# A change to a kernel

A Trainium2 kernel in Tile. Each change is traced through the code before it is run; then its result is given, and at the end why.

## The inputs

From the reference program:

~~~python
D_MODEL = 1024
BATCH = 1
SEQ = 2048
DEPTH = 1
HEAD_DIM = 64
N_HEADS = D_MODEL // HEAD_DIM
N_SB_HEADS = N_HEADS // 2
N_CA_HEADS = N_HEADS - N_SB_HEADS
D_SB = N_SB_HEADS * HEAD_DIM
D_CA = N_CA_HEADS * HEAD_DIM
D_IN = 3 * D_SB + 3 * D_CA
D_FF = 4 * D_MODEL
CHUNK = 64
LEFT_CHUNKS = 8
BAND = (LEFT_CHUNKS + 1) * CHUNK
REL_CLIP = 128
N_REL = 2 * REL_CLIP + 1
Q_BLOCK = 128
EPS = 1e-6
NEG_INF = -1e30
kernel_name = "hybrid_stickbreak_chunkrel_adaln_encoder"
_drawn_inputs = setup_inputs
def setup_inputs(seed: int = 0) -> dict:
    key = jax.random.key(seed)
    ks = jax.random.split(key, 16)
    f32 = jnp.float32
    x = jax.random.normal(ks[0], (BATCH, SEQ, D_MODEL), f32)
    c = jax.random.normal(ks[1], (BATCH, D_MODEL), f32)
    g_norm1 = 1.0 + 0.01 * jax.random.normal(ks[2], (DEPTH, D_MODEL), f32)
    w_in = jax.random.normal(ks[3], (DEPTH, D_MODEL, D_IN), f32) * D_MODEL ** -0.5
    g_q = 1.0 + 0.01 * jax.random.normal(ks[4], (DEPTH, HEAD_DIM), f32)
    g_k = 1.0 + 0.01 * jax.random.normal(ks[5], (DEPTH, HEAD_DIM), f32)
    rel_bias = 0.1 * jax.random.normal(ks[6], (DEPTH, N_CA_HEADS, N_REL), f32)
    w_o = jax.random.normal(ks[7], (DEPTH, D_MODEL, D_MODEL), f32) * D_MODEL ** -0.5
    g_norm2 = 1.0 + 0.01 * jax.random.normal(ks[8], (DEPTH, D_MODEL), f32)
    w1 = jax.random.normal(ks[9], (DEPTH, D_MODEL, D_FF), f32) * D_MODEL ** -0.5
    w2 = jax.random.normal(ks[10], (DEPTH, D_FF, D_MODEL), f32) * D_FF ** -0.5
    w_ada = jax.random.normal(ks[11], (DEPTH, D_MODEL, 6 * D_MODEL), f32) * (0.5 * D_MODEL ** -0.5)
    b_ada = 0.01 * jax.random.normal(ks[12], (DEPTH, 6 * D_MODEL), f32)
    return {"x": x, "c": c, "g_norm1": g_norm1, "w_in": w_in, "g_q": g_q, "g_k": g_k,
            "rel_bias": rel_bias, "w_o": w_o, "g_norm2": g_norm2, "w1": w1, "w2": w2,
            "w_ada": w_ada, "b_ada": b_ada}
def setup_inputs(seed=0):
    import zlib
    import numpy as np
    out = dict(_drawn_inputs(seed))
    spreads = {}
    factors = {'g_norm1': 8.0, 'g_q': 8.0, 'g_k': 8.0, 'rel_bias': 8.0, 'g_norm2': 8.0, 'b_ada': 3.443}
    for name, (base, spread) in spreads.items():
        noise = np.random.default_rng([zlib.crc32(name.encode()), seed]).standard_normal(out[name].shape)
        drawn = base * np.exp(spread * noise) if base else spread * noise
        out[name] = __import__('jax').numpy.asarray(drawn.astype(out[name].dtype))
    for name, factor in factors.items():
        out[name] = (out[name] * factor).astype(out[name].dtype)
    return out
~~~

## The kernel

This version passes the check below. Parts that the changes do not touch are left out, as marked.

~~~python
from contextlib import ExitStack
from itertools import product
import concourse.bass as bass
import concourse.tile as tile
from concourse import mybir
from concourse.masks import make_identity
from concourse._compat import with_exitstack
F32 = mybir.dt.float32
F32R = mybir.dt.float32r
BF16 = mybir.dt.bfloat16
AF = mybir.ActivationFunctionType
ALU = mybir.AluOpType
AX = mybir.AxisListType
PSUM = bass.MemoryType.PSUM
DRAM = bass.MemoryType.DRAM
P = 128
S = 2048
D = 1024
HD = 64
NH = 8
DFF = 4096
KT = D // P
TB = 512
NTB = S // TB
CW = 256
# ... lines 26 to 33 left out
class Banks:
    def __init__(self, *homes):
        self.homes = list(homes)
    def tile(self, shape, dtype, tag, name):
        pl, tag, bufs = self.homes.pop(0)
        self.homes.append((pl, tag, bufs))
        return pl.tile(shape, dtype, tag=tag, name=name, bufs=bufs)
class Later:
    def __init__(self):
        self.jobs = []
    def add(self, ticks, job):
        self.jobs.append([ticks, job])
    def tick(self):
        for j in self.jobs:
            j[0] -= 1
        now = [j for j in self.jobs if j[0] <= 0]
        self.jobs = [j for j in self.jobs if j[0] > 0]
        for j in now:
            j[1]()
    def flush(self):
        while self.jobs:
            self.jobs.pop(0)[1]()
@with_exitstack
def encoder_kernel(ctx, tc, xT, c, g1, g2, w_in, w_rest, gqk, bias, w_o, w1, w2, w_ada, b_ada, out):
    nc = tc.nc
    act, dve, pool, sp = nc.scalar, nc.vector, nc.gpsimd, nc.sync
    pe = Ordered(tc, nc.tensor)
    osp = Ordered(tc, nc.sync)
    WIN = 640
    cpool = ctx.enter_context(tc.tile_pool(name="cpool", bufs=1))
    dram = ctx.enter_context(tc.tile_pool(name="dram", bufs=1, space=DRAM))
    rp = ctx.enter_context(tc.tile_pool(name="rp", bufs=2))
    rows = {}
    ring = ctx.enter_context(tc.tile_pool(name="ring", bufs=3))
    padr = ctx.enter_context(tc.tile_pool(name="padr", bufs=1, side="right"))
    padr.tile([P, 56], F32, tag="pad", name="padr")
    pz = ctx.enter_context(tc.tile_pool(name="pz", bufs=4, space=PSUM))
    zb, db = (pz, "z", 4), (pz, "ps", 2)
    dense = Banks(db)
    hx = ctx.enter_context(ExitStack())
    hxp = hx.enter_context(tc.tile_pool(name="hxp", bufs=KT))
    def scratch(name, shape, *counts):
        return {i: dram.tile(shape, F32, name=name + "_".join(map(str, i))) for i in product(*map(range, counts))}
    scr_q = scratch("scr_q", [P, 2, TB], 2, NTB, NH // 2)
    scr_k = scratch("scr_k", [2, P, TB], 2, NTB, NH // 2)
    scr_v = scratch("scr_v", [NH // 2, P, TB // P, 2 * HD], 2, NTB, 2)
    scr_m = scratch("scr_m", [P, 2, TB], NTB, KT)
    scr_x = scratch("scr_x", [P, TB], NTB, KT)
# ... lines 82 to 88 stand in the diff
    vcol = cpool.tile([P, 2, NH // 2, 4 * NTB], F32, name="vcol")[:, 0]
    pool.memset(vcol, 0.0)
    ones = cpool.tile([P, P], F32, name="ones")
    pool.memset(ones, 1.0)
    zero = cpool.tile([P, 1], F32, name="zero")
    pool.memset(zero, 0.0)
    mhalf = cpool.tile([P, 2 * NH], F32, name="mhalf")
# ... lines 96 to 102 left out
    cols = cpool.tile([P, 184], F32, name="cols")
    pool.memset(cols, 0.0)
    small = {t: [cols[:, 8 * (4 * i + j) : 8 * (4 * i + j) + 1] for j in range(4)] for i, t in enumerate(("m0", "m1", "l", "r"))}
# ... lines 106 to 108 left out
    later = Later()
    def split(hi, lo, src, lo_eng=None):
        act.copy(hi, src)
        (lo_eng or dve).tensor_tensor(lo, src, hi.bitcast(F32), op=ALU.subtract)
# ... lines 113 to 119 left out
    def norm_sums(pl, src, tg, eng=None):
        acc = pl.tile([P, TB], F32, tag="nsa", name=f"nsa{tg}")
        for k in range(KT):
            x = src(k)
# ... lines 124 to 126 left out
            sq = pl.tile([P, TB], F32, tag="nsq", name=f"nsq{tg}_{k}")
# ... lines 128 to 130 left out
    def norm_rstd(pl, pp, acc, tg, meanwhile=None):
        pv = pp.tile([P, TB], F32, tag="ps", name=f"pv{tg}")
        for i in range(4):
            pe.matmul(pv[:, i : i + 1], acc[:, i * P : (i + 1) * P], ones[:, 0:1], start=True, stop=True)
        v = pl.tile([P, 4], F32, tag="nv", name=f"nv{tg}")
        dve.tensor_scalar(v, pv[:, 0:4], 1.0 / D, EPS, op0=ALU.mult, op1=ALU.add)
        y = pl.tile([P, 4], F32, tag="ny", name=f"ny{tg}")
        t = pl.tile([P, 4], F32, tag="nt", name=f"nt{tg}")
# ... lines 139 to 141 left out
        dg = pl.tile([P, 4, P], F32, tag="ndg", name=f"ndg{tg}", bufs=1)
# ... lines 143 to 146 left out
    def norm_spread(pp, dg, tg):
        pr = pp.tile([P, TB], F32, tag="ps", name=f"pr{tg}")
        for i in range(4):
            pe.matmul(pr[:, i * P : (i + 1) * P], ones, dg[:, i, :], start=True, stop=True)
        return pr
    def norm_apply(which, x, k, dst, pl, tg):
# ... lines 153 to 156 left out
        split(hi, lo, x)
    def mm3(ps, st_hi, st_lo, mv_hi, mv_lo, first, last, more=False):
        pe.matmul(ps, st_hi, mv_hi, start=first, stop=False, skip_group_check=more)
        pe.matmul(ps, st_hi, mv_lo, start=False, stop=False, skip_group_check=more)
        pe.matmul(ps, st_lo, mv_hi, start=False, stop=last, skip_group_check=more)
    def store_qk(kind, ca, ps, st, pair, tb, g=None):
        if g is None:
            split(st[:, 0, :], st[:, 1, :], ps)
        else:
            act.activation(st[:, 0, :], ps, AF.Copy, scale=g)
            dve.scalar_tensor_tensor(st[:, 1, :], ps, g, st[:, 0, :].bitcast(F32), op0=ALU.mult, op1=ALU.subtract)
        at = (ca, tb, pair)
        sp.dma_start(scr_k[at].rearrange("l d t -> d l t") if kind else scr_q[at], st.bitcast(F32))
    def store_v(ca, ps, pl, hf, tb, t2, nm):
        sv = pl.tile([P, 4, 2, 2, HD], F32R, tag="st", name=f"sv{nm}")
        split(sv[:, :, :, 0, :], sv[:, :, :, 1, :], ps.rearrange("p (t h d) -> p h t d", t=2, d=HD))
        sp.dma_start(
# ... lines 174 to 191 stand in the diff
        stores.append(lambda: sp.dma_start(scr_x[g, n], xr))
    def load_residual(g, n, pl):
        xr = temp(f"xr{g}_{n}") if drain else pl.tile([P, TB], F32, tag="xr", name=f"xr{g}_{n}")
        sp.dma_start(xr, xT[n * P : (n + 1) * P, g * TB : (g + 1) * TB])
        return xr
    CAQK, VALS = (6, 8), (4, 10)
    WT = 9
    pa, er = ctx.enter_context(ExitStack()), ctx.enter_context(ExitStack())
    if True:
        xp = er.enter_context(tc.tile_pool(name="xp", bufs=KT + 2, side="right"))
        adaw = er.enter_context(tc.tile_pool(name="adaw", bufs=4, side="right"))
        hp = er.enter_context(tc.tile_pool(name="hp", bufs=1, side="right"))
# ... lines 204 to 206 left out
        stp = pa.enter_context(tc.tile_pool(name="stp", bufs=6))
# ... lines 208 to 210 left out
        cb = stp.tile([P, D], F32, tag="bg", name="cb", bufs=2)
        cg = stp.tile([P, D], F32, tag="bg", name="cg", bufs=2)
# ... lines 213 to 216 left out
        behind = Later()
        norms = Later()
        def ada(j):
            wa = adaw.tile([P, D], F32, tag="wa", name=f"wa{j}")
            sp.dma_start(wa, w_ada[j * P : (j + 1) * P, :])
            behind.add(4, lambda: ada_column(j, wa))
# ... lines 223 to 225 left out
        raws, wts, free = {}, {}, [WT]
        def load_raw(key, m, q=None):
            p = key[1]
            if p < 4:
                raws[key, 0] = ring.tile([P, KT, CW], F32, tag="r8", name=f"wr{key[0]}_{p}")
                src = w_in[p]
            else:
                raws[key, m] = ring.tile([P, KT // 2, TB], F32, tag="r8", name=f"wr{key[0]}_{p}_{m}")
                src = w_rest[p // 2 - 2][:, m * KT // 2 : (m + 1) * KT // 2, :]
            (q or sp).dma_start(raws[key, m], src)
# ... lines 236 to 240 left out
        def weight_parts(key, m):
# ... lines 242 to 244 left out
            if p < 4:
                src = raws[key, 0][:, 2 * m : 2 * m + 2, :]
                hi, lo = (four(w)[:, :, l, :] for l in range(2))
            else:
                src = raws[key, m // 4][:, m % 4, :]
# ... lines 250 to 261 left out
        def weight_of(key, k):
            if key[1] < 4:
                return [four(wts[key][k // 2])[:, k % 2, l, :] for l in range(2)]
            return wts[key][k][:, 0, :], wts[key][k][:, 1, :]
# ... lines 266 to 275 left out
        def stage(nm):
            return stp.tile([P, 2, TB], F32R, tag="st", name=f"st{nm}")
        def project(key, tb, ht, last):
            f, piece = key
            nm = f"{f}_{piece}_{tb}"
            if piece < 4:
                kind, hf = divmod(piece, 2)
                for n in range(2):
                    ps = pp.tile([P, TB], F32, tag="ps", name=f"pq{nm}_{n}")
                    cl = slice(n * P, (n + 1) * P)
                    if last and n:
                        pump()
                    for k in range(KT):
                        hi, lo = weight_of(key, k)
# ... lines 290 to 294 left out
                    store_qk(kind, 0, ps, stage(f"{nm}_{n}"), hf * 2 + n, tb)
                    yield
                return
            kind, ca = piece // 2 % 3, piece // 6
            qh = []
            for tt in range(4):
                ps = pp.tile([P, TB], F32, tag="ps", name=f"pt{nm}_{tt}")
                tl = slice(tt * P, (tt + 1) * P)
                if last and tt == 3:
                    pump()
                for k in range(KT):
                    mm3(ps, ht[k][:, 0, tl], ht[k][:, 1, tl], *weight_of(key, k), k == 0, k == KT - 1)
                    if last and tt == 3:
                        free[0] += 1
# ... lines 309 to 315 stand in the diff
                    if tt % 2 == 0:
                        svs = [
                            stp.tile([P, NH // 2, 2, 2, HD], F32R, tag="st", name=f"sv{nm}_{tt}_{hf}") for hf in range(2)
                        ]
                    for hf, sv in enumerate(svs):
                        half = ps[:, hf * CW : (hf + 1) * CW].rearrange("p (h d) -> p h d", d=HD)
                        split(sv[:, :, tt % 2, 0, :], sv[:, :, tt % 2, 1, :], half)
                        if tt % 2:
                            sp.dma_start(
                                scr_v[ca, tb, hf][:, :, tt - 1 : tt + 1, :].rearrange("h p t e -> p h (t e)"),
                                sv.rearrange("p h t l d -> p h (t l d)").bitcast(F32),
# ... lines 327 to 329 left out
                sq = np_.tile([P, TB], F32, tag="nsq", name=f"csq{nm}_{tt}")
                act.activation(sq, ps, AF.Square)
                v = np_.tile([P, NH], F32, tag="cv", name=f"cv{nm}_{tt}")
                dve.tensor_reduce(v, sq.rearrange("p (h d) -> p h d", d=HD), axis=AX.X, op=ALU.add)
                dve.tensor_scalar(v, v, 1.0 / HD, EPS, op0=ALU.mult, op1=ALU.add)
                y = np_.tile([P, NH], F32, tag="cy", name=f"cy{nm}_{tt}")
                t = np_.tile([P, NH], F32, tag="ct", name=f"ct{nm}_{tt}")
                rsqrt(y, v, t)
                def scale(tt=tt, ps=ps, y=y):
                    q = stp.tile([P, TB], F32, tag="qh", name=f"qh{nm}_{tt}", bufs=6)
                    qh.append(q)
                    dve.tensor_tensor(
                        q.rearrange("p (h d) -> p h d", d=HD), ps.rearrange("p (h d) -> p h d", d=HD),
                        y.unsqueeze(2).to_broadcast([P, NH, HD]), op=ALU.mult,
                    )
                scales.append([0, scale])
                if tt == 3:
                    def turn(n):
                        pt = pq.tile([P, TB], F32, tag="ps", name=f"px{nm}_{n}")
                        for i in range(4):
                            pe.transpose(pt[:, i * P : (i + 1) * P], qh[i][:, n * P : (n + 1) * P], ident)
                        store_qk(kind, 1, pt, stage(f"{nm}_{n}"), n, tb, gqk_s[:, kind : kind + 1])
# ... lines 352 to 396 stand in the diff
            def rest():
                hi, lo = (stp.tile([P, KT, P], F32R, tag="st", name=f"wo{x}{n}") for x in "hl")
                split(hi, lo, raw)
                for l, w in enumerate((hi, lo)):
                    sp.dma_start(scr_wo[n,][:, l, :, :], w.bitcast(F32))
            behind.add(4, rest)
        def prepare_bias(h):
            b = stp.tile([P, WIN], F32, tag="bg", name=f"b{h}", bufs=2)
            sp.dma_start(b, bias[h])
            def rest():
                pool.memset(b[0:HD, WIN - HD :], NEG)
                pool.memset(b[HD:P, 0:HD], NEG)
# ... lines 409 to 416 stand in the diff
        count = {key: 4 if key[1] < 4 else KT for key in keys}
        def load_raws(*q):
            while loads and len(raws) - sum(len(wts.get(k, ())) >= (4 if k[1] < 4 else 4 * m + 4) for k, m in raws) < 3:
                load_raw(*loads.pop(0), *q)
        def load_x(tb, q=None):
# ... lines 422 to 426 left out
        def start_norm(tb, wait, more):
            tg = f"a{tb}"
            acc = norm_sums(np_, lambda k: xts[tb][k], tg)
            def second():
                dg = norm_rstd(np_, pq, acc, tg)
                def third():
                    r = norm_spread(pq, dg, tg)
                    for k, x in enumerate(xts[tb]):
                        dve.scalar_tensor_tensor(x, x, aff[:, 0, k : k + 1], r, op0=ALU.mult, op1=ALU.mult)
                norms.add(more, third)
            norms.add(wait, second)
        def end_norm(tb, ht):
            hts[tb] = ht
            for k, x in enumerate(xts[tb]):
                b = mod[:, k : k + 1]
                act.activation(ht[k][:, 0, :], x, AF.Identity, bias=b)
                dve.scalar_tensor_tensor(
                    ht[k][:, 1, :], x, b, ht[k][:, 0, :].bitcast(F32), op0=ALU.add, op1=ALU.subtract
                )
        whole = {}
        def h_tile(tb):
            if tb % 2:
                return [hxp.tile([P, 2, TB], F32R, tag="hx", name=f"ht{tb}_{k}") for k in range(KT)]
            whole[tb] = hp.tile([P, KT, 2, TB], F32R, tag="hp", name=f"ht{tb}")
            return [whole[tb][:, k] for k in range(KT)]
        act, dve, pool = (Ordered(tc, e) for e in (act, dve, pool))
        act.activation(cg[:, 0:1], zero, AF.Sigmoid)
        load_x(3, osp)
        osp.dma_start(cb, c.partition_broadcast(P))
        osp.dma_start(bcol, b_ada)
        osp.dma_start(gcol[:, 0, :], g1)
# ... lines 458 to 461 left out
                wraw.append(ring.tile([P, 2, 3, CW], F32, tag="r8", name=f"wf{k}"))
# ... lines 463 to 482 left out
        hts[3] = h_tile(3)
        wide = hp.tile([P, KT, 2, 2, CW], F32R, tag="hp", name="wide")
        w2s = [four(w_tile(f"first_{m}")) for m in range(4)]
        pss = [b.tile([P, TB], F32, tag="ps", name=f"pq{p}_3_{n}") for b, (p, n) in zip((pp, pp, pq) * 2, product(first, range(2)))]
        def first_w(k):
            wr = wraw[k // 2][:, k % 2]
            split(wide[:, k, 0, :, :], wide[:, k, 1, :, :], wr[:, 0:2, :], pool)
            split(w2s[k // 2][:, k % 2, 0], w2s[k // 2][:, k % 2, 1], wr[:, 2, :], pool)
# ... lines 491 to 494 left out
        norm_apply(0, xts[3][0], 0, hts[3], np_, "a3")
# ... lines 496 to 498 left out
        for k in range(KT):
# ... lines 500 to 505 left out
            if k:
                norm_apply(0, xts[3][k], k, hts[3], np_, "a3")
# ... lines 508 to 511 left out
            if k == KT - 3:
                load_raw(*loads.pop(0), osp)
                load_x(2, osp)
# ... lines 515 to 517 left out
            for m, p in enumerate(first):
                hi, lo = [w2s[k // 2][:, k % 2, l] if p == 2 else wide[:, k, l, p] for l in range(2)]
                for n in range(2):
                    cl = slice(n * P, (n + 1) * P)
                    mm3(
                        pss[2 * m + n], hi[:, cl], lo[:, cl], hts[3][k][:, 0, :], hts[3][k][:, 1, :],
# ... lines 524 to 526 left out
        sp = osp
        load_raws()
        for m, p in enumerate(first):
            for n in range(2):
                grp, hf = divmod(p, 2)
# ... lines 532 to 538 stand in the diff
            todo.insert(6 * i + 5, (4.4, lambda i=i: prepare_wo(i)))
        credit = 0.0
        start_norm(2, 2, 2)
        def hook(job, n):
            if (job, n) == ((0, 3, 3), 1):
                dve.tensor_scalar_mul(gqk_s[:, 0:1], gqk_sb[:, 0:1], 0.125)
                dve.tensor_copy(gqk_s[:, 1:2], gqk_sb[:, 1:2])
                for p in range(2):
                    sp.dma_start(scr_w[p,], wide[:, :, :, p, :].bitcast(F32))
            if (job, n) == ((0, 6, 3), 2):
                norms.flush()
# ... lines 550 to 556 stand in the diff
                end_norm(1, h_tile(1))
                load_x(0)
                behind.add(2, lambda: start_norm(0, 3, 2))
            if (job, n) == ((1, 6, 1), 2):
                norms.flush()
                end_norm(0, h_tile(0))
            if (job, n) == ((1, 6, 0), 1):
                sp.dma_start(scr_h, whole[0].bitcast(F32))
        def run_job(n):
            nonlocal credit
            key, t = jobs[n][:2], jobs[n][2]
            last = n + 1 == len(jobs) or jobs[n + 1][:2] != key
            load_raws()
            if last and key != keys[-1]:
                after = keys[keys.index(key) + 1]
                coming.extend((after, m) for m in range(len(wts.get(after, ())), count[after]))
            bank = project(key, t, hts[t], last)
            for b in range(2 if key[1] < 4 else 4):
                hook(jobs[n], b)
                next(bank)
# ... lines 577 to 583 stand in the diff
                    credit -= cost
            for _ in bank:
                pass
            assert not coming
        for n in range(len(jobs) - 1):
            run_job(n)
        for _, job in todo:
            job()
        todo.clear()
        behind.flush()
# ... lines 594 to 596 left out
    if True:
        kp0 = ph.enter_context(tc.tile_pool(name="kp0", bufs=3, side="right"))
        zp = ph.enter_context(tc.tile_pool(name="zp", bufs=4, side="right"))
# ... lines 600 to 602 left out
        ldq = osp
        sp = nc.sync
        held = kp0.tile([P, TB], F32, tag="held", name="held", bufs=1)
# ... lines 606 to 610 left out
        def load_q(ca, h, g):
            q = kp0.tile([P, 2, TB], F32R, tag="q", name=f"q{ca}_{h}_{g}")
            r = (h % 2) * HD
            for dup in range(2):
                ldq.dma_start(q[dup * HD : (dup + 1) * HD, :, :].bitcast(F32), scr_q[ca, g, h // 2][r : r + HD])
            return q
        def load_k(ca, h, tb, n, nm):
            k = (kp1 if ca else kp0).tile([P, n * TB], F32R, tag=f"k{ca}", name=f"k{ca}_{h}_{nm}")
            r = (h % 2) * HD
            for i in range(n):
                for l in range(2):
                    ldq.dma_start(
                        k[l * HD : (l + 1) * HD, i * TB : (i + 1) * TB].bitcast(F32),
                        scr_k[ca, tb + i, h // 2][l, r : r + HD],
                    )
            return k
        def load_v(ca, h, tb, n, nm):
# ... lines 628 to 634 left out
        def finish(u):
            r = (u.h % 2) * HD
            q = HD - r
# ... lines 638 to 640 left out
            act.copy(tmp[r : r + HD, :], u.acc[q : q + HD, :])
            act.copy(o[r : r + HD, :], u.acc[r : r + HD, :])
            if u.h % 2:
                soon.append(lambda: total(u, o, tmp))
        def total(u, o, tmp):
            pool.tensor_tensor(o, o, tmp, op=ALU.add)
            if not u.ca:
                c = vcol[:, u.h // 2, 4 * u.g : 4 * u.g + 4].unsqueeze(2).to_broadcast([P, 4, P])
# ... lines 649 to 651 left out
        def keep(u, o):
            os = op.tile([P, 2, TB], F32R, tag="os", name=f"os{u.nm}", bufs=1)
            split(os[:, 0, :], os[:, 1, :], o, pool)
            q = act if u is units[-1] else sp
            q.dma_start(scr_m[u.g, u.ca * 4 + u.h // 2], os.bitcast(F32))
            if u.ca and u.h == NH - 1 and u.g > 0:
                filler.append(Filler(outproj, u.g))
        pend = {}
        class Unit:
            def __init__(self, h, g, first, last):
                self.h, self.g, self.first, self.last = h, g, first, last
                self.nm = f"{self.ca}_{h}_{g}"
                self.ws = []
                self.wt = {}
            def transposes(self, j):
                kb, q0, q1 = self.blocks[j]
                nm = f"{self.nm}_{kb}"
                wt = pz.tile([P, TB], F32, tag="z", name=f"wt{nm}")
                for qi in range(q0, q1):
                    pe.transpose(wt[:, qi * P : (qi + 1) * P], self.weights(qi, kb), ident)
                self.wt[j] = wt
            def parts(self, j):
                kb, q0, q1 = self.blocks[j]
                nm = f"{self.nm}_{kb}"
                wt = self.wt[j]
# ... lines 677 to 683 stand in the diff
                    pend["acc"] = ppo.tile([P, TB], F32, tag="acc", name=f"acc{self.nm}")
                self.acc = pend["acc"]
                wh, wl, cols, kb = self.wt.pop(j)
                end = self.last and j == len(self.blocks) - 1
                pe.matmul(self.acc[:, cols], self.v[:, kb, :], wh[:, cols], start=self.first and j == 0, stop=False)
                pe.matmul(self.acc[:, cols], self.v[:, kb, :], wl[:, cols], start=False, stop=end)
                if end:
                    soon.append(lambda: finish(self))
        class SB(Unit):
            ca = 0
            def __init__(self, h, g, c):
                self.c = c
                super().__init__(h, g, c == g, c == NTB - 1)
# ... lines 697 to 700 left out
            def load(self):
                if self.first:
                    pend["q"] = load_q(0, self.h, self.g)
                    pend["last"] = [None] * 4
                self.q = pend["q"]
# ... lines 706 to 713 stand in the diff
                c0 = qi * P if self.diag else 0
                n = TB - c0
                self.z = z = pz.tile([P, TB], F32, tag="z", name=f"z{nm}")
                qs = slice(qi * P, (qi + 1) * P)
                pe.matmul(z[:, :n], self.q[:, 0, qs], self.k[:, c0:], start=True, stop=False)
# ... lines 719 to 739 left out
        class CA(Unit):
            ca = 1
            def __init__(self, h, g):
                super().__init__(h, g, True, True)
                self.weight = 0.9 * (1 if g < NTB - 1 else 0.55)
                self.nk = min(2 * TB, S - g * TB)
                order = [3] + [kb for kb in (4, 2, 1, 0, 5, 6, 7) if kb < self.nk // P]
                self.blocks = [(kb, max(0, kb - 4), min(4, kb + 1)) for kb in order]
            def load(self):
# ... lines 749 to 751 left out
                self.bt = op.tile([P, WIN], F32, tag="bias", name=f"bias{h}_{g}", bufs=2)
# ... lines 753 to 809 left out
        RESTS = {"wait": 4, "start": 3}
        resident = {}
        turn = [0]
        class Filler:
            def __init__(self, make, *x):
                self.tiles, self.firsts, self.got = [], [], []
                self.gen = make(self, *x)
                self.src = next(self.gen)
            def weight(self):
                if self.firsts:
                    self.got.append(self.firsts.pop(0)())
            def weights(self):
                while self.firsts:
                    self.weight()
                return self.got
            def fetch(self, n):
                while len(self.tiles) < n:
                    pl = (hx2, hxp, hxp)[turn[0] % 3]
                    turn[0] += 1
                    for k in range(len(self.tiles), len(self.tiles) + KT // 2):
                        t = pl.tile([P, 2, TB], F32R, tag="hx", name=f"fx{turn[0]}_{k}")
                        sp.dma_start(t.bitcast(F32), self.src(k))
                        self.tiles.append(t)
            def ahead(self):
                if self.src:
                    self.fetch(KT // 2)
            def moving(self):
                if self.src:
                    self.fetch(KT)
                return self.tiles
        def fill_qkv(self, tb, ht, pieces):
            def load(piece, i):
                w = ring.tile([P, KT // 2, 2, CW], F32R, tag="r8", name=f"fw{tb}_{piece}_{i}")
# ... lines 843 to 849 left out
            yield "wait" if tb == 0 else "start"
            for n, piece in enumerate(pieces):
                grp, hf = divmod(piece, 2)
                w, nxt = nxt, []
                for j in range(2):
# ... lines 855 to 857 left out
                    ps = dense.tile([P, TB], F32, tag="ps", name=f"p{nm}")
                    last = 0 if grp < 2 else 1
                    for tt in range(last + 1):
                        tl = slice((2 * j + tt) * P, (2 * j + tt + 1) * P)
                        for k in range(KT):
                            if j and tt == last and k in (0, 4):
# ... lines 864 to 868 left out
                            for i, (a, b) in enumerate(((0, 0), (0, 1), (1, 0))):
# ... lines 870 to 873 left out
                                else:
                                    pe.matmul(ps[:, tt * CW : (tt + 1) * CW], ht[k][:, b, tl], wk[:, a, :], **flags)
                                    yield 0.5
                    def keep():
                        if grp < 2:
                            st = fp.tile([P, 2, TB], F32R, tag="st", name=f"st{nm}")
                            store_qk(grp, 0, ps, st, hf * 2 + j, tb)
                        elif grp == 2:
                            late_values(tb, hf, j, ps, nm)
                        else:
                            store_v(grp // 3, ps, fp, hf, tb, j, nm)
# ... lines 885 to 916 stand in the diff
                sp.dma_start(w.bitcast(F32), scr_wo[n,])
                return w
            self.firsts = [lambda n=n: load(n) for n in range(2)]
            yield lambda k: scr_m[g, k]
            mx = self.moving()
            ws = self.weights()
            rx = load_residual(g, 0, xrp)
            yield "wait"
            for n in range(KT):
                w, xr = ws.pop(0), rx
# ... lines 927 to 930 left out
                elif g > 1:
                    yield "weight"
                if n + 1 < KT:
                    rx = load_residual(g, n + 1, xrp)
                else:
                    yield "ahead"
                ps = dense.tile([P, TB], F32, tag="ps", name=f"po{g}_{n}")
                for k in range(KT):
                    for i, (l, m) in enumerate(((0, 0), (0, 1), (1, 0))):
# ... lines 940 to 943 left out
                yield lambda n=n, ps=ps, xr=xr: finish_row(g, n, ps, xr)
        def finish_row(g, n, ps, xr):
            residual(g, n, ps, xr)
            if g < 2 and drain:
                return
            stores.pop()()
            if g < 2:
                return
            def square():
                sq = rows[g] if n == 0 else op.tile([P, TB], F32, tag="otmp", name=f"sq{g}_{n}")
                act.activation(sq, xr, AF.Square)
                if n:
                    soon.append(lambda: add(sq))
            def add(sq):
                pool.tensor_tensor(rows[g], rows[g], sq, op=ALU.add)
                if n == KT - 1:
                    later.add(3, second)
            def second():
                dg = norm_rstd(op, dense, rows[g], f"m{g}")
                later.add(5, lambda: third(dg))
            def third(dg):
                pr = dense.tile([P, TB], F32, tag="ps", name=f"prm{g}")
                for i in range(4):
                    pe.matmul(pr[:, i * P : (i + 1) * P], ones, dg[:, i, :], start=True, stop=True)
                later.add(1, lambda: dve.tensor_copy(rows[g], pr))
# ... lines 969 to 973 left out
        AVLAG = 3
        CAP = 5
        units = []
        for g in range(NTB - 1, -1, -1):
# ... lines 978 to 984 stand in the diff
        rest = 0
        late, soon, first = [], [], []
        def fill(part):
            nonlocal credit, rest, work, weight
            credit = min(credit, CAP) + part * (work - credit) / (weight * 0.95)
            weight -= part
            rest = max(0, rest - 1)
            while credit >= 1 and filler and not rest:
                got = next(filler[0].gen, None)
                if got is None:
                    filler.pop(0)
                elif got == "ahead":
                    for f in filler[1:2]:
                        f.ahead()
                elif got == "weight":
                    for f in filler[1:2]:
                        f.weight()
                elif callable(got):
                    soon.append(got)
                    rest = 1
                elif got in RESTS:
                    rest = RESTS[got]
                else:
                    credit -= got
# ... lines 1009 to 1014 left out
        def load(u):
            need = (10, 11) if u.ca else (2, 3, 0, 1) + ((4, 5) if u.g == 0 else ())
            if u.g < 2:
                while not all((p, u.g) in have for p in need):
                    for job in soon:
                        job()
                    soon.clear()
                    force(filler[0])
# ... lines 1023 to 1029 left out
        run_job(len(jobs) - 1)
        units[0].scores(0)
        behind.flush()
        later.flush()
        pa.close()
        hx2 = hx.enter_context(tc.tile_pool(name="hx2", bufs=KT // 2))
        xrp = hx.enter_context(tc.tile_pool(name="xrp", bufs=3))
        kp1 = ph.enter_context(tc.tile_pool(name="kp1", bufs=3, side="right"))
        op = ph.enter_context(tc.tile_pool(name="op", bufs=2))
        pado = ph.enter_context(tc.tile_pool(name="pado", bufs=1))
        pado.tile([P, 80], F32, tag="pad", name="pado")
# ... lines 1041 to 1046 stand in the diff
                if i // STEPS + AHEAD < len(units):
                    load(units[i // STEPS + AHEAD])
            vi = i - VST
            if vi >= 0 and vi % STEPS == 0 and vi // STEPS < len(units):
                units[vi // STEPS].load_values()
# ... lines 1052 to 1065 left out
            for j in js:
                back.parts(j)
# ... lines 1068 to 1070 left out
            for job in done:
                job()
            while len(late) > AVLAG:
                value(*late.pop(0))
            if i + 1 < len(steps):
                u, st = steps[i + 1]
                u.scores(st)
            fill(front.weight if front else 0.6)
            later.tick()
# ... lines 1080 to 1083 left out
        later.flush()
    sp = osp
    drain.append(True)
# ... lines 1087 to 1093 left out
    if True:
# ... lines 1095 to 1101 left out
        def operand(src, nm, eng=None, dst=None):
# ... lines 1103 to 1108 left out
            return homes[-1].tile(shape, dtype, tag="r8", name=name)
# ... lines 1110 to 1117 left out
            return pp.tile([P, TB], F32, tag="ps", name=f"ps{nm}")
        steps, jobs = [], {}
# ... lines 1120 to 1122 left out
        def norm2(tb, step):
# ... lines 1124 to 1128 left out
            def add(k):
                x = xs.pop(k)
                act.activation(x if k else acc, x, AF.Square)
                if k:
                    dve.tensor_tensor(acc, acc, x, op=ALU.add)
            def second():
                dg = norm_rstd(np2, pp, acc, f"m{tb}")
                def third():
                    pr = bank(f"r{tb}")
# ... lines 1138 to 1146 left out
        def right_blocks(mb, k, home):
# ... lines 1148 to 1158 left out
            def less(nm, a, b):
                column_sum(dve, y[nm], y[a], y[b], ALU.subtract)
# ... lines 1161 to 1193 left out
        class First(Step):
            pair = {}
# ... lines 1196 to 1199 left out
            def prepare(self, home=None):
# ... lines 1201 to 1203 left out
                src = {1: d["11"], 2: d["12"], 4: d["22"]}.get(i)
# ... lines 1205 to 1292 left out
        class Second(Step):
            tiles = frees = 2
            banks, raws, whole = {}, {}, {}
# ... lines 1296 to 1361 left out
        class Mixed(Step):
            parts = {}
# ... lines 1364 to 1375 left out
                    self.w = ring.tile([P, 2, KT, P], F32R, tag="r8", name=f"wo{g}_{n}")
# ... lines 1377 to 1468 left out
                firsts = spare.tile([P, 2, 2, TB], F32R, tag="r8", name="opr")
# ... lines 1470 to 1511 left out
~~~

## The check

Each version is built for the chip and then run in the instruction-level simulator with its race detector on. The run must end, and the outputs must be finite and agree with the reference within bounds. A version can fail by a data race, a semaphore race, a deadlock, NaN or inf, wrong values, a read of memory that it has not written, or a refusal by the build. The simulator fills memory that was never written with NaN and refuses most reads of bytes that still belong to an earlier tile. Tile gives a tile its slot at its first write; tiles of one tag take their slots in the order in which the code first writes them, while other ready work may be reordered; a deadlock over slots is found when the kernel is built.

## Change 1, to the kernel above

~~~diff
--- before.py
+++ after.py
@@ -82,7 +82,7 @@
     scr_w = scratch("scr_w", [P, KT, 2, CW], 12)
     scr_wo = scratch("scr_wo", [P, 2, KT, P], KT)
     scr_b = scratch("scr_b", [P, WIN], NH)
-    scr_f = dram.tile([4 * NTB + 1, NH * HD, 1], F32, name="scr_f")
+    scr_r = dram.tile([S + P, NH * HD], F32, name="scr_r")
     scr_h = dram.tile([P, KT, 2, TB], F32, name="scr_h")
     ident = cpool.tile([P, P], F32, name="ident")
     make_identity(nc, ident)
@@ -174,18 +174,32 @@
             scr_v[ca, tb, hf][:, :, 2 * t2 : 2 * t2 + 2, :].rearrange("h p t e -> p h (t e)"),
             sv.rearrange("p h t l d -> p h (t l d)").bitcast(F32),
         )
-    def step_down(nx, raw):
-        act.dma_start(nx[0 : P - 1], raw[1:P])
-    def step_over(nx, raw):
-        act.dma_start(nx[P - 1 : P], raw[0:1])
-    def next_block(tb, cols):
-        return scr_f[4 * tb + 4 : 4 * tb + 5, cols, :].rearrange("i p o -> i (p o)")
-    def first_row(tb, t, cols):
-        return scr_f[4 * tb + t : 4 * tb + t + 1, cols, :].rearrange("i p o -> i (p o)")
-    def first_values(tb, pairs):
-        for pr in pairs:
-            src = scr_f[4 * tb : 4 * tb + 4, pr * P : (pr + 1) * P, :].rearrange("i p o -> p i o")
+    def token_rows(tb, t, n, cols, by=0):
+        r = tb * TB + t * P + by
+        return scr_r[r : r + n * P, cols].rearrange("(t p) e -> p t e", p=P)
+    def first_values(tb):
+        for pr in range(NH // 2):
+            src = scr_r[tb * TB : (tb + 1) * TB, pr * P : (pr + 1) * P].rearrange("(i r) p -> p i r", r=P)[:, :, 0:1]
             sp.dma_start(vcol[:, pr, 4 * tb : 4 * tb + 4].unsqueeze(2), src)
+    stepped = set()
+    def step_values(tb, t, pl, tag, bufs, clock, wait):
+        pair = pl.tile([P, 2, TB], F32, tag=tag, name=f"vp{tb}_{t}", bufs=bufs)
+        for by in range(2):
+            sp.dma_start(pair[:, by], token_rows(tb, t, 1, slice(None), by)[:, 0])
+        def less():
+            pool.tensor_tensor(pair[:, 1], pair[:, 1], pair[:, 0], op=ALU.subtract)
+            clock.add(1, parts)
+        def parts():
+            sv = pl.tile([P, NH, 2, HD], F32R, tag="st", name=f"sv{tb}_{t}")
+            split(sv[:, :, 0, :], sv[:, :, 1, :], pair[:, 1].rearrange("p (h d) -> p h d", d=HD))
+            for hf in range(2):
+                sp.dma_start(
+                    scr_v[0, tb, hf][:, :, t, :].rearrange("h p e -> p h e"),
+                    sv[:, hf * NH // 2 : (hf + 1) * NH // 2].rearrange("p h l d -> p h (l d)").bitcast(F32),
+                )
+            stepped.add((tb, t))
+        clock.add(wait, less)
+    stores, drain = [], []
     stores, drain = [], []
     def residual(g, n, ps, xr):
         dve.scalar_tensor_tensor(xr, ps, mod[:, 2 * KT + n : 2 * KT + n + 1], xr, op0=ALU.mult, op1=ALU.add)
@@ -309,7 +323,11 @@
                         pump()
                 scale_last()
                 if kind == 2 and not ca:
-                    step_values(tb, tt, ps, nm)
+                    raw = stp.tile([P, TB], F32, tag="qh", name=f"vr{nm}_{tt}", bufs=6)
+                    act.copy(raw, ps)
+                    sp.dma_start(token_rows(tb, tt, 1, slice(None))[:, 0], raw)
+                    if tt == 3 and tb > 1:
+                        behind.add(7, lambda: step_later(tb))
                     yield
                     continue
                 if kind == 2:
@@ -352,45 +370,10 @@
                     for n in range(4):
                         later.add(3 + n // 2, lambda n=n: turn(n))
                 yield
-        before, halves = {}, []
-        def step_values(tb, tt, ps, nm):
-            raw = stp.tile([P, TB], F32, tag="qh", name=f"vr{nm}_{tt}", bufs=6)
-            if tb > 1:
-                nx = stp.tile([P, TB], F32, tag="qh", name=f"vn{nm}_{tt}", bufs=6)
-            elif tt % 2:
-                nx = before["pair"][:, 1]
-            else:
-                before["pair"] = stp.tile([P, 2, TB], F32, tag="bg", name=f"vn{nm}_{tt}", bufs=2)
-                nx = before["pair"][:, 0]
-            act.copy(raw, ps)
-            step_down(nx, raw)
-            act.dma_start(first_row(tb, tt, slice(None)), raw[0:1])
-            if tt:
-                step_over(before[tt - 1][1], raw)
-            before[tt] = raw, nx
-            if tt:
-                behind.add(1, lambda: follow(tt - 1, nm))
-            if tt == 3:
-                act.dma_start(nx[P - 1 : P], next_block(tb, slice(None)))
-                behind.add(1, lambda: follow(tt, nm))
-                behind.add(4, lambda: first_values(tb, range(NH // 2)))
-        def follow(t, nm):
-            raw, nx = before[t]
-            pool.tensor_tensor(nx, nx, raw, op=ALU.subtract)
-            def parts():
-                if t % 2 == 0:
-                    halves[:] = [
-                        stp.tile([P, NH // 2, 2, 2, HD], F32R, tag="st", name=f"sv{nm}_{t}_{hf}") for hf in range(2)
-                    ]
-                for hf, sv in enumerate(halves):
-                    half = nx[:, hf * CW : (hf + 1) * CW].rearrange("p (h d) -> p h d", d=HD)
-                    split(sv[:, :, t % 2, 0, :], sv[:, :, t % 2, 1, :], half)
-                    if t % 2:
-                        sp.dma_start(
-                            scr_v[0, int(nm[-1]), hf][:, :, t - 1 : t + 1, :].rearrange("h p t e -> p h (t e)"),
-                            sv.rearrange("p h t l d -> p h (t l d)").bitcast(F32),
-                        )
-            behind.add(1, parts)
+        def step_later(tb):
+            todo.insert(0, (0.5, lambda: first_values(tb)))
+            for t in range(4):
+                todo.insert(3 * t + 1, (4.4, lambda t=t: step_values(tb, t, stp, "bg", 2, behind, 4)))
         def prepare_wo(n):
             raw = stp.tile([P, KT, P], F32, tag="bg", name=f"wo{n}", bufs=2)
             sp.dma_start(raw, w_o[n])
@@ -409,8 +392,8 @@
                 sp.dma_start(scr_b[h,], b)
             behind.add(4, rest)
         xts, hts = {}, {}
-        jobs = [(0, 3, 3), (0, 6, 3), (0, 6, 2), (2, 3, 2), (2, 2, 2), (0, 8, 3), (0, 8, 2), (2, 0, 2), (2, 1, 2)]
-        jobs += [(0, p, t) for p in (4, 10) for t in (3, 2)]
+        jobs = [(0, 3, 3), (0, 6, 3), (0, 6, 2), (2, 3, 2), (2, 2, 2), (0, 4, 3), (0, 4, 2), (2, 0, 2), (2, 1, 2)]
+        jobs += [(0, p, t) for p in (8, 10) for t in (3, 2)]
         jobs += [(1, p, t) for p, t in ((6, 1), (6, 0), (8, 1), (8, 0), (4, 1))]
         keys = list(dict.fromkeys((f, p) for f, p, _ in jobs))
         loads = [(key, m) for key in keys for m in range(1 if key[1] < 4 else 2)]
@@ -532,7 +515,7 @@
                 store_qk(grp, 0, pss[2 * m + n], stage(f"f{p}_3_{n}"), hf * 2 + n, 3)
         osp.dma_start(gcol[:, 1, :], g2)
         osp.dma_start(gqk_sb, gqk)
-        osp.dma_start(scr_f[4 * NTB].rearrange("(p f) o -> p (f o)", p=P), vcol[:, 0, : NH * HD // P])
+        osp.dma_start(scr_r[S, :].rearrange("(p f) -> p f", p=P), vcol[:, 0, : NH * HD // P])
         todo = [(1.5, lambda j=j: ada(j)) for j in range(2 * KT, 6 * KT)]
         for i in range(NH):
             todo.insert(6 * i + 2, (1.8, lambda i=i: prepare_bias(i)))
@@ -550,7 +533,7 @@
                 end_norm(2, h_tile(2))
             if (job, n) == ((0, 6, 2), 1):
                 load_x(1)
-            if (job, n) == ((0, 4, 3), 0):
+            if (job, n) == ((0, 8, 3), 0):
                 start_norm(1, 5, 3)
             if (job, n) == ((0, 10, 2), 0):
                 norms.flush()
@@ -577,7 +560,7 @@
                 behind.tick()
                 norms.tick()
                 later.tick()
-                credit += (2.4 if key[0] else 1.65) if key[1] > 3 else 1.0 * key[0]
+                credit += (2.7 if key[0] else 1.9) if key[1] > 3 else 1.0 * key[0]
                 while todo and credit > 0:
                     cost, job = todo.pop(0)
                     job()
@@ -677,7 +660,13 @@
                 wh = wtp.tile([P, TB], F32R, tag="wth", name=f"wth{nm}")
                 wl = wtp.tile([P, TB], F32R, tag="wtl", name=f"wtl{nm}")
                 cols = slice(q0 * P, q1 * P)
-                split(wh[:, cols], wl[:, cols], wt[:, cols])
+                if j % 2 == 0 and not self.ca:
+                    whole = wl[:, cols].bitcast(F32)
+                    act.copy(whole, wt[:, cols])
+                    pool.tensor_copy(wh[:, cols], whole)
+                    pool.tensor_tensor(wl[:, cols], whole, wh[:, cols].bitcast(F32), op=ALU.subtract)
+                else:
+                    split(wh[:, cols], wl[:, cols], wt[:, cols])
                 self.wt[j] = (wh, wl, cols, kb)
             def values(self, j):
                 if j == 0 and self.first:
@@ -706,8 +695,7 @@
                 self.carry = pend["last"]
                 self.k = load_k(0, self.h, self.c, 1, f"{self.g}_{self.c}")
             def load_values(self):
-                if self.c == 0:
-                    assert {(0, hf, j) for hf in range(2) for j in range(2)} <= stepped
+                assert {(self.c, t) for t in range(4)} <= stepped, (self.nm, stepped)
                 self.v = load_v(0, self.h, self.c, 1, f"{self.g}_{self.c}")
             def scores(self, qi):
                 nm = f"{self.nm}_{qi}"
@@ -885,32 +873,16 @@
                         if j:
                             have.add((piece, tb))
                     yield keep
-        raws = {}
         def late_values(tb, hf, j, ps, nm):
-            cols = slice(hf * CW, (hf + 1) * CW)
-            raw = fp.tile([P, 2, CW], F32, tag="vr", name=f"vr{nm}", bufs=2)
-            nx = xrp.tile([P, 2, CW], F32, tag="xr", name=f"vn{nm}")
+            raw = xrp.tile([P, 2, CW], F32, tag="xr", name=f"vr{nm}")
             act.copy(raw, ps.rearrange("p (t c) -> p t c", t=2))
-            step_down(nx, raw)
-            step_over(nx[:, 0], raw[:, 1])
-            for t in range(2):
-                act.dma_start(first_row(tb, 2 * j + t, cols), raw[0:1, t])
-            if j:
-                step_over(raws[0][1][:, 1], raw[:, 0])
-                act.dma_start(nx[P - 1 : P, 1], next_block(tb, cols))
-            raws[j] = raw, nx
-            if not j:
-                return
-            for i in range(2):
-                later.add(2 + i, lambda i=i, r=raws[i]: late_follow(tb, hf, i, *r, nm))
-            later.add(6, lambda: first_values(tb, (2 * hf, 2 * hf + 1)))
-        def late_follow(tb, hf, j, raw, nx, nm):
-            pool.tensor_tensor(nx, nx, raw, op=ALU.subtract)
-            def parts():
-                store_v(0, nx.rearrange("p t c -> p (t c)"), fp, hf, tb, j, f"{nm}_{j}")
-                stepped.add((tb, hf, j))
-            later.add(1, parts)
-        stepped = set()
+            sp.dma_start(token_rows(tb, 2 * j, 2, slice(hf * CW, (hf + 1) * CW)), raw)
+            if hf and j:
+                late_steps(tb, 14)
+        def late_steps(tb, wait):
+            later.add(wait, lambda: first_values(tb))
+            for t in range(4):
+                later.add(wait + 12 * t, lambda t=t: step_values(tb, t, fp, "vr", 1, later, 8))
         def outproj(self, g):
             def load(n):
                 w = ring.tile([P, 2, KT, P], F32R, tag="r8", name=f"ow{g}_{n}")
@@ -978,7 +950,7 @@
             units += [SB(h, g, c) for h in range(NH) for c in range(g, NTB)]
             units += [CA(h, g) for h in range(NH)]
         have = set()
-        filler = [Filler(fill_qkv, 1, hts[1], (2, 3, 0, 1, 10, 11)), Filler(fill_qkv, 0, None, (2, 3, 0, 1, 4, 5, 10, 11))]
+        filler = [Filler(fill_qkv, 1, hts[1], (2, 3, 0, 1, 10, 11)), Filler(fill_qkv, 0, None, (4, 5, 2, 3, 0, 1, 10, 11))]
         work = 14 * 48.0 + 5 * KT * KT * 3 / 2
         weight = STEPS * sum(u.weight for u in units) + LAG * 0.6
         credit = 0.0
@@ -1041,6 +1013,7 @@
         fp = ph.enter_context(tc.tile_pool(name="fp", bufs=3))
         wtp = ph.enter_context(tc.tile_pool(name="wtp", bufs=4))
         ldq = sp
+        late_steps(1, 12)
         steps = [(u, st) for u in units for st in range(STEPS)]
         for i in range(len(steps) + LAG):
             if i % STEPS == 0:
~~~

### Trace

1. Hunks in order:
   - `scr_f` becomes `scr_r` [2176, 512] in DRAM.
   - The `step_down`/`step_over`/`first_row` helpers go. `token_rows`, a new `first_values` and `step_values` arrive; `stores, drain` is written twice.
   - Value jobs store `raw` (tag "qh") to `scr_r`, and `step_later(tb)` runs 7 ticks on for tb 3 and 2.
   - `step_later` inserts five jobs into `todo`; the pairs use tag "bg", bufs 2.
   - Pieces 4 and 8 swap in `jobs`, and the hook key follows.
   - The zero row moves to `scr_r[S]`.
   - Credit per tick goes from 1.65/2.4 to 1.9/2.7.
   - `parts` gets a Pool form of the split for even j in SB units.
   - The `stepped` assert widens.
   - `late_values` uses "xr"; `late_steps` uses fp "vr", bufs 1.
   - The tb 0 filler order becomes (4,5,2,3,0,1,10,11), and `late_steps(1, 12)` is added.

2. `scr_r` indices. `r = tb * TB + t * P + by`, then 128 rows. First: tb 0, t 0, rows 0..127, then 1..128. Middle: tb 2, t 3, by 1 gives rows 1409..1536, and row 1536 belongs to tb 3. Last: tb 3, t 3, by 1 gives rows 1921..2048. Row 2048 is S, written from `vcol[:, 0, : NH * HD // P]`, [128, 4] zeros, before any step. Is row 1536 written before tb 2 reads it? Job (0,4,3) precedes (0,4,2). Row 1024 (for tb 1) comes from (0,4,2), and row 512 (for tb 0) from (1,4,1). All are written earlier in program order.

3. `first_values`: 512 rows viewed `"(i r) p -> p i r"` with r=128, sliced `0:1`, give [128, 4, 1], equal to `vcol[:, pr, 4*tb:4*tb+4].unsqueeze(2)`. These are rows 0, 128, 256 and 384 of the block, the same rows that `first_row` saved.

4. `step_values` shapes. `sv` is [P,8,2,64], 1024 words, equal to the other "st" tiles. The store goes to `scr_v[0,tb,hf][:, :, t, :]` as [P,4,128] in l, d order, matching the old `(t l d)` layout at fixed t. `pair[:,1] - pair[:,0]` is next minus own, as before. Sound.

5. Pool split. `act.copy(whole, wt)` moves PSUM to SBUF; Pool then reads and writes only SBUF. The Trainium skill's PSUM page bars GpSimd from PSUM, and no Pool operand lies there. The last writer of both `wh` and `wl` writes as F32R. Whether a builder check dislikes the earlier F32 write into `wl` is not shown. The Pool reads cover the same partitions each core owns, so the skill's warning about Q7 cores does not bite.

6. Late phase. `late_steps(1, 12)`: pairs at ticks 12, 24, 36, 48, each held 8+1 ticks, so one "vr" slot suffices. "vr" is 4 KiB, as two 2 KiB slots were. tb 1 is done near tick 57; with 4 steps per unit, g=3 and g=2 precede its first use with 40 units. The tb 0 pieces 4 and 5 now lead the second filler, 8 of 14 pieces and before g=0, so the assert has room as far as printed lines show.

7. `todo` against credit. Does the queue still drain by ticks before `for _, job in todo: job()`?
   - Original cost: 32 ada at 1.5 = 48.0, 8 bias at 1.8 = 14.4, 8 wo at 4.4 = 35.2, total 97.6.
   - Added: 2 × (0.5 + 4 × 4.4) = 36.2. New total 133.8.
   - Old credit before the last job: 32 ticks × 1.65 + 8 × 2.0 + 16 × 2.4 = 107.2, above 97.6, so the old queue emptied.
   - New credit: 32 × 1.9 = 60.8 (pieces 6, 4, 8, 10 of fold 0), 8 × 2.0 = 16, 16 × 2.7 = 43.2 (pieces 6 and 8 of fold 1). Total 120.0, below 133.8.

   The queue does not empty.

8. What remains. Inserts at `6*i+2` and `6*i+5` make the tail `a a b6 a a w6 a a b7 a a w7` (a = ada, b = bias, w = wo); the step jobs enter near the front. Cumulative cost before each: b6 112.4, ada 114.2 and 115.7, w6 117.2, ada 121.6 and 123.1, b7 124.6, ada 126.4 and 127.9, w7 129.4. In the last 16 ticks the credit total is 111.9 after tick 13, 114.6 after 14, 117.3 after 15 and 120.0 after 16. So b6 runs at tick 14 and w6 at tick 15; nothing runs at 16. Both rests are `behind.add(4, rest)`, so neither has fired when the loop ends.

9. The flush. `for _, job in todo: job()` then traces a, a, b7, a, a, w7 with no ticks, and only afterwards `behind.flush()`. Tag "bg" has 2 slots, held by b6 and w6. `prepare_bias` does `sp.dma_start(b, bias[h])`, and its release needs the later `sp.dma_start(scr_b[h,], b)`. `prepare_wo` loads with `sp.dma_start(raw, w_o[n])` and releases after `split(hi, lo, raw)`. Here `sp = osp`, that is `Ordered(tc, nc.sync)`.

10. Can a slot still free itself? b7's load may take w6's slot, because w6 frees through Act and DVE alone, its two "st" tiles having room among six. Then w7's load needs b6's or b7's slot. Both free only after their `scr_b` stores, which are traced in `behind.flush()`, after w7's load on the same ordered sync stream. w7's load waits for a store, and that store stands behind w7's load. If b7 waits for b6 instead, the cycle comes one tile sooner.

11. Could the cycle be loosened? The class `Ordered` is in left-out lines; its name and use for `osp` indicate program order on that engine. The four flush-time ada tiles also exceed the 4 "wa" slots with four pending, but the printed lines do not show whether `ada_column` needs sync, so nothing rests on that. The old code never had this state, because its queue emptied with 9.6 credit to spare.

12. Mid-run "bg" pressure. A step pair is held 5 ticks and releases through Pool, Act and DVE; a third tile can briefly stall sync. That alone resolves, since only bias tiles need a later sync store to free their slot.

13. Weighing. Indices, shapes and data order close. The untuned budget (133.8 against 120.0) leaves b7 and w7 to a tickless flush with b6 and w6 still open, giving a slot cycle on the ordered sync queue, found at build on any schedule that honours that order. Doubts over the F32 write in step 5 rank lower. The forecast is a deadlock over the "bg" slots.

Verdict before the run: it deadlocks (chance of passing: 12 in 100).

### Result

The version deadlocked.

~~~text
DeadlockException: Deadlock detected!
Tile wo7_3773 (needed by I-3774, InstDMACopy from kernel.py::33) is waiting for a slot of tag 'bg' of pool 'stp' (bufs=2); all of that tag's slots are held by b6_3629, b7_3767.
Tile q0_3_3_4060 (needed by I-4061, InstDMACopy from kernel.py::598) is waiting for a slot of tag 'q' of pool 'kp0' (bufs=3); all of that tag's slots are held by q0_0_3_3823, q0_1_3_3829, q0_2_3_4016.
Tile k0_3_3_3_4063 (needed by I-4064, InstDMACopy from kernel.py::605) is waiting for a slot of tag 'k0' of pool 'kp0' (bufs=3); all of that tag's slots are held by k0_0_3_3_3826, k0_1_3_3_3832, k0_2_3_3_4019.
Tile v0_3_3_3_4235 (needed by I-4236, InstDMACopy from kernel.py::613) is waiting for a slot of tag 'v0' of pool 'kp0' (bufs=3); all of that tag's slots are held by v0_0_3_3_4038, v0_1_3_3_4082, v0_2_3_3_4141.
Tile fw1_3_1_4319 (needed by I-4320, InstDMACopy from kernel.py::831) is waiting for a slot of tag 'r8' of pool 'ring' (bufs=3); all of that tag's slots are held by fw1_2_0_4028, fw1_2_1_4030, fw1_3_0_4228.
Tile fx2_4_7111 (needed by I-7112, InstDMACopy from kernel.py::819) is waiting for a slot of tag 'hx' of pool 'hxp' (bufs=8); all of that tag's slots are held by ht1_0_2624, ht1_1_2625, ht1_2_2626, ht1_3_2627, ht1_4_2628, ht1_5_2629, ht1_6_2630, ht1_7_2631.
If the tiles on a line above must be live at the same time, raise bufs= for their tag or give some of them another tag.
  line 1480, in kernel: with tile.TileContext(nc) as tc:
~~~

## Trying a fix

Steps 9 and 10 found this fault: `wo7` waits for a `bg` slot (bufs=2) held by `b6` and `b7`. Their stores wait in `behind`. A repair must release earlier rests between leftover jobs. Ticking there cures it under any credit, so the new tuning can stay.

~~~diff
--- before.py
+++ after.py
@@ -572,4 +572,5 @@
             run_job(n)
         for _, job in todo:
+            behind.tick()
             job()
         todo.clear()
~~~

After the last of the 16 ticks, `b6` has 2 ticks left and `w6` has 3. The added ticks trace both rests before `b7` loads, so `b7` and `w7` find slots whose releases precede them. Four-tick `ada` rests now also run in between. The asserts already held while tracing. The larger risk is a later fault the deadlock hid: the single `vr` slot, or Pool's rounding into `wh`. Passing is still likelier. Chance of passing: 72 in 100.

The patched version was refused by the build.

~~~text
DOES NOT COMPILE: [INTERNAL_ERROR] [NCC_INLA001] Unhandled exception with message: === BIR verification failed ===
Reason: Instruction output is consumed by FP32r matmult I-4170 but is not rounded to FP32r
Instruction: I-4116
Opcode: TensorCopy
Instruction Source: (TensorCopy: I-4116)Source Kernel "kernel:"File "kernel.py",line 33
Output index: 0
Argument AP:
Access Pattern: [[512,128],[1,512]]
Offset: 0
Memory Location: {wtl0_0_3_3_3_4115}@SB<0,131840>(128x2048)#Internal DebugInfo: <wtl0_0_3_3_3_4115||[128, 512]>
[cut]
~~~

### A second try, on top of the first

The first try's slot deadlock is gone; a fault that it hid now shows. The build's verifier rejects I-4116, a TensorCopy writing all 512 columns of `wtl0_0_3_3_3`, because matmul I-4170 reads that tile as FP32r. The writer is `act.copy(whole, wt[:, cols])`: change 1 sets `whole = wl[:, cols].bitcast(F32)`, an unrounded F32 view of `wl`. Pool later overwrites it as F32R, but step 5's reliance on the last writer does not satisfy the verifier, which judges this earlier write too. A repair that keeps the split on Pool must give the unrounded value a tile that no FP32r matmul reads. A separate F32 tile in the `wtl` tag does so without extra SBUF and keeps the split on Pool. No other printed line computes an unrounded result into a matmul operand. The message is cut.

~~~diff
--- before.py
+++ after.py
@@ -663,5 +663,5 @@
                 cols = slice(q0 * P, q1 * P)
                 if j % 2 == 0 and not self.ca:
-                    whole = wl[:, cols].bitcast(F32)
+                    whole = wtp.tile([P, TB], F32, tag="wtl", name=f"wtf{nm}")[:, cols]
                     act.copy(whole, wt[:, cols])
                     pool.tensor_copy(wh[:, cols], whole)
~~~

`wl` and `wh` now receive only F32R results, so the verifier has no unrounded writer left here. Both tiles are 2 KiB, so no pool grows. The risk is slots: with AVLAG 3 likely leaving three `wl` tiles live, `whole` takes the fourth and `wl` waits for the oldest value matmul, traced shortly after in the same step and not dependent on this Pool work. A race or a late value store could still show; passing is likelier. Chance of passing: 66 in 100.

The patched version passed the check.

The patched version, not run on a chip, passes. The first patch removes the slot cycle and the second removes the write that the verifier refused. The second changes no value: by the printed code Pool already rewrote those columns of `wl` as F32R, with the same arithmetic, before the matmul read them. The price is one `wtl` slot held briefly by `whole`; a tile under its own tag would also serve if SBUF has room for it, which the printed lines do not show. "A repair must release earlier rests" is too strong: a higher `credit +=` also empties `todo`. "Under any credit" is false, since one tick may start several jobs. "No other printed line" overlooks F32 matmuls on `acc`. The live-tile count guessed at left-out lines.

## Why change 1 failed

The deciding rule comes from the code and the first message: a load waiting for a slot must not precede, on its own ordered queue, the store that frees it. Before the change the queue emptied during the ticks, so no load was left to the tickless loop.

The second rule comes from the build's refusal: a TensorCopy that writes into a tile that an FP32r matmul reads must round its output, even where a later write replaces it. The DMA loads through `bitcast(F32)` in `load_q` and `load_k` are accepted. The former `split` wrote both halves as F32R.

On a chip. The build stops while the instructions are being ordered, so no program exists and nothing reaches a chip.

The trace in hindsight. The forecast was right, and steps 7 to 10 decided it. The message confirms step 10's first branch, in which b7 takes w6's slot, and it fits the program order that step 11 inferred for the left-out `Ordered`. Step 6 rested on the unprinted value of `STEPS`, and step 11 left the hidden `ada_column` open. Step 5's doubt over the F32 write into `wl` proved to be a real second fault, which the first one hid; the patched version no longer has that write.

To carry over. When jobs are added to a credit-paced queue, recount total cost against total credit, then check what a tickless drain leaves open: a load must not wait for a slot whose freeing store is traced behind it on the same ordered queue. Keep a compute engine's unrounded scratch out of tiles that FP32r matmuls read.
